# A change to a kernel

A Trainium2 kernel in raw Bass. Each change is traced through the code before it is run; then its result is given, and at the end why.

## The inputs

From the reference program:

~~~python
D_MODEL = 1024
BATCH = 1
SEQ = 512
DEPTH = 2
N_MIXERS = 2
N_A_LAYERS = (DEPTH + 1) // 2
N_B_LAYERS = DEPTH // 2
RMS_EPS = 1e-6
LRU_WIDTH = D_MODEL
LRU_HEADS = 4
LRU_BLOCK = LRU_WIDTH // LRU_HEADS
CONV_WIDTH = 4
LRU_C = 8.0
RWKV_HEAD = 64
RWKV_HEADS = D_MODEL // RWKV_HEAD
DECAY_LORA = 64
AAA_LORA = 64
GATE_LORA = 128
RWKV_GN_EPS = 64e-5
MEM_LEN = 256
MEM_HEADS = 4
MEM_HEAD_DIM = D_MODEL // MEM_HEADS
D_FF = 4 * D_MODEL
DEPTH_2 = 1
N_MEM = 256
EPS = 1e-6
HEAD_DIM = 64
DIL_PATTERNS = ((128, 1), (512, 4), (2048, 16))
N_GROUPS = len(DIL_PATTERNS)
ATTN_SLOTS = 4
ATTN_HEADS = N_GROUPS * ATTN_SLOTS
ATTN_WIDTH = ATTN_HEADS * HEAD_DIM
ATTN_OUT = ATTN_SLOTS * HEAD_DIM
ROT_DIM = HEAD_DIM // 4
ROPE_THETA = 500000.0
CONV_WIDTH_2 = 768
CONV_K = 3
MEM_HEAD_DIM_2 = 128
MEM_WIDTH = MEM_HEADS * MEM_HEAD_DIM_2
N_BRANCH = 3
IN_COLS = sum(IN_SIZES)
IN_SPLITS = tuple(int(c) for c in np.cumsum(IN_SIZES)[:-1])
N_EXPERT_GROUPS = 4
EXPERTS_PER_GROUP = 8
def setup_inputs(seed=0):
    out = dict(first_inputs(seed))
    for name, value in second_inputs(seed + 1).items():
        if name != "x":
            out[name + "_2"] = value
    return out
def setup_inputs(seed=0):
    import zlib
    import numpy as np
    out = dict(_drawn_inputs(seed))
    spreads = {}
    factors = {'a_gate_b': 7.372,
     'b_w1': 8.0,
     'b_w2': 8.0,
     'b_gn_b': 8.0,
     'g_mem_2': 8.0,
     'g_qn_attn_2': 8.0,
     'g_kn_attn_2': 8.0,
     'g_qn_mem_2': 8.0,
     'g_kn_mem_2': 8.0,
     'b_router_group_2': 33.897,
     'b_router_expert_2': 42.78,
     'g_ffn_2': 5.077}
    for name, (base, spread) in spreads.items():
        noise = np.random.default_rng([zlib.crc32(name.encode()), seed]).standard_normal(out[name].shape)
        drawn = base * np.exp(spread * noise) if base else spread * noise
        out[name] = __import__('jax').numpy.asarray(drawn.astype(out[name].dtype))
    for name, factor in factors.items():
        out[name] = (out[name] * factor).astype(out[name].dtype)
    return out
~~~

## The kernel

This version passes the check below. Parts that the changes do not touch are left out, as marked.

~~~python
from contextlib import ExitStack
import numpy as np
import concourse.bass as bass
from concourse import mybir
F32 = mybir.dt.float32
I32 = mybir.dt.int32
F32R = mybir.dt.float32r
U32 = mybir.dt.uint32
ALU = mybir.AluOpType
ACT = mybir.ActivationFunctionType
AX_X = mybir.AxisListType.X
P = 128
D = 1024
T = 512
DT = D // P
TT = T // P
# ... lines 17 to 23 left out
HD = 64
CH = 32
# ... lines 26 to 39 left out
    cols, at = {}, 0
# ... lines 41 to 64 left out
def constants():
    c = {r: np.zeros((P, w), np.float32) for r, w in CWIDTH.items()}
    def put(name, a):
        region, at, n = CCOL[name]
# ... lines 69 to 72 left out
    put("blk", (i[:, None] // HD == i[None] // HD))
    put("reset", (np.arange(T) % CH != 0)[None].repeat(P, 0))
    same = i[:, None] // CH == i[None] // CH
# ... lines 76 to 79 left out
    for h in (0, HD):
# ... lines 81 to 84 left out
    d = i % HD
# ... lines 86 to 102 left out
class Lin:
    def __init__(self, name, src, cols, k=D, kind="chan", evac="act", w=None, rows=TT,
# ... lines 105 to 112 left out
        self.after = after
        self.chunks, self.tiles = [], 0
        for c0 in range(0, cols, w):
# ... lines 116 to 118 left out
            self.tiles += -(-ww // P) if kind == "chan" else rows
        self.rows = rows
# ... lines 121 to 123 left out
SHARED = {
# ... lines 125 to 130 left out
    "rwkv_pair_by_vector": ["strict_ready", "power_turned", "inverse_started", "grams_masked",
                            "rb_kept", "inverse_ready"],
# ... lines 133 to 135 left out
    "rwkv_chunk_by_vector": ["u_ready", "state_summed", "state_ready", "wkv_added"],
    "rwkv_chunk_products": ["u_part_done", "state_part_done", "wkv_done"],
# ... lines 138 to 157 left out
def program(nc, a, out, phases, known):
    ctx = ExitStack()
    with ctx:
# ... lines 161 to 167 left out
        def mark(name, key, by=1):
            s = sem(name)
            given[GROUP.get(name, name)] += by
            assert (name, key) not in marked, (name, key)
            marked[name, key] = given[GROUP.get(name, name)]
            return s, by
        def at(name, key):
            if known is None:
                return sem(name), 1
            v = known[name, key]
            return at(*v) if isinstance(v, tuple) else (sem(name), v)
        def sb(name, shape, dt=F32):
            return ctx.enter_context(nc.sbuf_tensor(name, shape, dt))
        def both(name, shape, pieces=1):
# ... lines 182 to 189 left out
        A, AP = both("A", [P, 7 * 8, T], 7)
# ... lines 191 to 204 left out
        Pc = sb("Pc", [P, 8, T // CH])
        small = sb("small", [P, 256])
        eps_sb = sb("eps_sb", [P, 8])
        BK = ctx.enter_context(nc.psum_tensor("product_banks", [P, 4, T], F32))
        banks = [BK[:, i, :] for i in range(4)]
# ... lines 210 to 215 left out
        S2 = ctx.enter_context(nc.psum_tensor("score_banks", [P, 2, T], F32))
        B6 = ctx.enter_context(nc.psum_tensor("turn_bank", [P, T], F32))
# ... lines 218 to 244 left out
        def memory_plan(i, tag, after=None):
            lin(tag + "k", a.c_w_kv[i][:, 0:D], D, after=after)
            lin(tag + "v", a.c_w_kv[i][:, D:2 * D], D, kind="row", rows=MT, w=256)
# ... lines 248 to 279 left out
        if "C" in phases:
            wi = a.w_in_2[0]
            lin("ck", a.w_mem_kv_2[0][:, 0:512], 512)
            lin("cv", a.w_mem_kv_2[0][:, 512:1024], 512, kind="row", rows=MT, w=256)
# ... lines 284 to 287 left out
            lin("va", wi[:, 1536:2304], 768, kind="row", rows=TT, w=256)
# ... lines 289 to 295 left out
        by_name, tile0, chunk0, tiles, nchunk = {}, {}, {}, [], 0
# ... lines 297 to 309 left out
        def last_use(L, n):
            if L.kind == "gates":
                return L.name, 8 * n + 7
            if L.kind == "row":
                return L.name, (n + 1) * L.rows - 1
# ... lines 315 to 317 left out
        NU_, SIDE = 4 * TT, 3
# ... lines 319 to 341 left out
        for name, free in (("w_o", ("rb_kept", (TT - 1, 7))), ("cx", ("masked", (NU_ - 1, 2)))):
# ... lines 343 to 466 left out
        def side_by_side(pe, L, rhs, n, square):
            s, k_last = split0[L.name], L.kt - 1
            assert L.kt == L.kc
            banks_, weights = [], [weight_parts(s + t) for t in range(SIDE)]
            for k in range(L.kt):
                x_hi, x_lo = rhs(k)
                for t in range(SIDE):
                    if k == 0:
                        pe.wait_ge(*at("weights_split", s + t))
                        banks_.append(bank_for(pe, L.name, t))
                    pe.wait_ge(*at("high_part_ready", (n, k)))
                    hi, lo = weights[t]
                    pe.matmul(banks_[t][:, :], hi[:, k, :], x_hi, start=(k == 0), stop=False)
                    pe.matmul(banks_[t][:, :], lo[:, k, :], x_hi, start=False, stop=False)
# ... lines 481 to 483 left out
                for t in range(SIDE):
                    mm = pe.matmul(banks_[t][:, :], weights[t][0][:, k, :], x_lo, start=False,
# ... lines 486 to 504 left out
        def product_rows(pe, name, lhs, ready, then=lambda t: None):
            L = by_name[name]
            for n, (kg, c0, ww) in enumerate(L.chunks):
                w = slot_of(pe, name, n, L.kc, ww)
                for m in range(L.rows):
                    bank = bank_for(pe, name, n * L.rows + m)
# ... lines 511 to 515 left out
                    mm.then_inc(*mark("products_done", (name, n * L.rows + m)))
                    then(n * L.rows + m)
# ... lines 518 to 564 left out
        def branch_square(act, n, t, src, **kw):
# ... lines 566 to 569 left out
            dst = ACC if t == 0 else SQ[:, 1, :] if t == DT - 1 else S2[:, t % 2, :]
            nc.scalar.activation(dst, src, ACT.Square, **kw).then_inc(
                *mark("squares_ready", (n, t)))
        def branch_add(dve, n, t):
# ... lines 574 to 576 left out
            nc.vector.tensor_tensor(ACC, S2[:, t % 2, :], ACC, ALU.add).then_inc(
# ... lines 578 to 854 left out
        scores = S2.rearrange("p a (b m) -> p (a b) m", b=2)
# ... lines 856 to 865 left out
        def turned_act(act, tag, h, dt):
            for m in range(MT):
# ... lines 868 to 870 left out
                nc.scalar.activation(turned(h, m), (B6 if m == 0 else B7)[:, :], ACT.Copy).then_inc(
# ... lines 872 to 907 left out
        def mix_pe(pe, tag, h, dt):
            pe.wait_ge(*at("probs_normed", (tag, h)))
            pe.wait_ge(*at("products_read_by_act", (tag + "v", by_name[tag + "v"].tiles - 1)))
            for m in range(MT):
                if h:
                    pe.wait_ge(*at("turned_ready", (tag, h - 1, m)))
                for q in range(TT):
                    mm = pe.transpose((B6 if m == 0 else B7)[:, q * P:(q + 1) * P],
# ... lines 916 to 961 left out
        HNORM = [(half[:, 108 + j, :], M, "ones", P, pc("knm")) for j in range(4)] + \
                [(tile(16 + j), T, "ones", P, pc("qnm")) for j in range(4)] + \
                [(tile(j), T, "blk", HD, pc("qn")) for j in range(6)] + \
                [(tile(6 + j), T, "blk", HD, pc("kn")) for j in range(6)]
        HREADY = [("ck", j) for j in range(4)] + [("cq", j) for j in range(4)] + \
                 [("qa", j) for j in range(6)] + [("ka", j) for j in range(6)]
        def hnorm_act(act, lo, hi, between):
# ... lines 969 to 978 left out
            for i in range(lo, hi):
# ... lines 980 to 988 left out
                nc.scalar.activation(TMP[:, i % 2, 0:w], (B6, B7)[i % 2][:, 0:w], ACT.Sqrt,
                                     scale=1.0 / HNORM[i][3], bias=eps_col(EPS)).then_inc(
                    *mark("head_root", i))
        def hnorm_pe(pe, lo, first, last):
            for i in range(lo + first, lo + last + 1):
# ... lines 994 to 1001 left out
                pe.matmul((B6, B7)[i % 2][:, 0:w], cc(HNORM[i][2]), SQ[:, i % 2, 0:w],
# ... lines 1003 to 1033 left out
        def rope_pe(pe):
            for i in range(12):
# ... lines 1036 to 1039 left out
                pe.matmul((B6, B7)[i % 2][:, :], cc("rot"), tile(i), start=True, stop=True).then_inc(
                    *mark("rotated", i))
        def rope_dve(dve):
            dve.wait_ge(*at("sine_ready", 0))
            dve.wait_ge(*at("head_normed", 19))
            for i in range(12):
                dve.wait_ge(*at("rotated", i))
                nc.vector.tensor_tensor(TMP[:, i % 2, :], (B6, B7)[i % 2][:, :], tile(19),
# ... lines 1048 to 1055 left out
        def score_set(i):
            return [BK[:, 0, :], BK[:, 1, :], BK[:, 2, :]] if i % 2 == 0 else \
                [BK[:, 3, :], S2[:, 0, :], S2[:, 1, :]]
# ... lines 1059 to 1087 left out
        def dil_mix_pe(pe, i):
            s, n = UNITS[i]
            pe.wait_ge(*at("dil_normed", i))
            for f, blocks in enumerate(fills(n)):
# ... lines 1092 to 1096 left out
                bank = (B6, B7)[g % 2]
# ... lines 1098 to 1104 left out
            for k, (g, m) in enumerate(blocks):
                pe.wait_ge(*at("dil_turned_read", (i, k // 4)))
                h = 4 * g + s
                mm = pe.matmul(out_, VA[:, m, h * HD:(h + 1) * HD],
# ... lines 1109 to 1154 left out
        def dil_turn_act(act, i):
            s, n = UNITS[i]
            for f, blocks in enumerate(fills(n)):
# ... lines 1158 to 1162 left out
                nc.scalar.activation(unit_turned(i)[:, 4 * f * P:4 * f * P + w],
                                     (B6, B7)[g % 2][:, 0:w], ACT.Copy).then_inc(
# ... lines 1165 to 1343 left out
        def onehot_dve(dve, shifted, n, dst):
            v = TIEV[:, :, 0:n]
            link(dve, nc.vector.tensor_scalar(v, shifted, 0.0, None, ALU.is_equal))
            link(dve, nc.vector.tensor_tensor(
                v, v, cc("tie", 0, n)[:, None, :].broadcast_to([P, 4, n]), ALU.mult))
            link(dve, nc.vector.tensor_reduce(TIEM, v, AX_X, ALU.max))
            link(dve, nc.vector.tensor_tensor(dst, v, TIEM[:, :, None].broadcast_to([P, 4, n]),
                                              ALU.is_equal))
        def wide(v, n):
            return v[:, :, None].broadcast_to([P, 4, n])
        def route_dve(dve):
# ... lines 1355 to 1359 left out
            link(dve, nc.vector.tensor_tensor(
                LG, BK[:, 0, 0:144].rearrange("p (m n) -> p m n", m=4),
                BR[:, None, :].broadcast_to([P, 4, 36]), ALU.add))
# ... lines 1363 to 1367 left out
            link(dve, nc.vector.tensor_tensor(
                PROD, LG[:, :, 4:36].rearrange("p m (g e) -> p m g e", g=4),
                OG[:, :, :, None].broadcast_to([P, 4, 4, 8]), ALU.mult))
# ... lines 1371 to 1381 left out
            for k, o in enumerate((O1, O2)):
                link(dve, nc.vector.tensor_tensor(
                    OE[k], OG[:, :, :, None].broadcast_to([P, 4, 4, 8]),
                    o[:, :, None, :].broadcast_to([P, 4, 4, 8]), ALU.mult))
# ... lines 1386 to 1394 left out
            link(dve, nc.vector.tensor_copy(CNT, BK[:, 1, 128:160]))
# ... lines 1396 to 1403 left out
            ranks = BK[:, 1, 0:128].rearrange("p (m n) -> p m n", m=4)
            link(dve, nc.vector.tensor_scalar(OVER, ranks, float(CAP), float(CAP), ALU.is_ge,
                                              ALU.mult))
            link(dve, nc.vector.tensor_tensor(
                OVER, OVER, JUMP[:, None, :].broadcast_to([P, 4, 32]), ALU.mult))
            link(dve, nc.vector.tensor_tensor(
                DEST, ranks, cc("first")[:, None, :].broadcast_to([P, 4, 32]), ALU.add))
# ... lines 1411 to 1416 left out
            link(dve, nc.vector.tensor_tensor(
                CMP, BEND[:, None, :].broadcast_to([P, NX, NE]),
                cc("extra")[:, :, None].broadcast_to([P, NX, NE]), ALU.is_le))
            link(dve, nc.vector.tensor_reduce(BF_, CMP, AX_X, ALU.add))
            link(dve, nc.vector.tensor_scalar(BF_, BF_, float(P), cc("row"), ALU.mult, ALU.add))
            nc.vector.tensor_copy(wrow[:, 0:NX], BF_).then_inc(*mark("extras_known", 0))
        def route_act(act, prev):
# ... lines 1424 to 1429 left out
            for key, dst in (("h2", HR), ("xr", XR)):
                for m in range(TT):
                    for g in range(2):
                        act.wait_ge(*at("turned", (key, m, g)))
                        nc.scalar.activation(dst[:, m, g * 512:(g + 1) * 512],
                                             (B6, B7)[g][:, :], ACT.Copy).then_inc(
                            *mark("rows_ready", (key, m, g)))
        def turn_rows_pe(pe, src, key, ready):
            for m in range(TT):
                for g in range(2):
                    for r in ready(m, g):
                        pe.wait_ge(*at(*r))
                    for i in range(4):
                        mm = pe.transpose((B6, B7)[g][:, i * P:(i + 1) * P],
                                          src(4 * g + i)[:, m * P:(m + 1) * P], ident)
                    mm.then_inc(*mark("turned", (key, m, g)))
        def route_pe(pe):
# ... lines 1447 to 1449 left out
            for m in range(TT):
                for k in range(8):
                    pe.wait_ge(*at("normed_ready", ("h2", k)))
                    mm = pe.matmul(BK[:, 0, 36 * m:36 * m + 36], hn(k)[:, m * P:(m + 1) * P],
# ... lines 1454 to 1460 left out
            for m in range(TT):
                for k in range(m + 1):
                    pe.matmul(BK[:, 1, 32 * m:32 * m + 32], ones if k < m else cc("tri"),
                              OM[:, k, :], start=(k == 0), stop=(k == m))
            for k in range(TT):
                mm = pe.matmul(BK[:, 1, 128:160], ones, OM[:, k, :], start=(k == 0), stop=(k == 3))
# ... lines 1467 to 1555 left out
        def pair_turn_pe(pe, b):
# ... lines 1557 to 1561 left out
            for g in range(2):
                for i in range(4):
                    mm = pe.transpose((B6, B7)[g][:, i * P:(i + 1) * P],
                                      XS[b % 2][:, 4 * g + i:D:DT], ident)
            mm.then_inc(*mark("pair_rows_turned", b))
        def pair_product_pe(pe, kind, b):
            for h in range(halves(b)):
                unit_ready(pe, (kind, b, h))
            for k in range(8):
                for h in range(halves(b)):
                    r = slice(CAP * h, CAP * h + CAP)
                    mm = pe.matmul(BK[r, 0 if kind == "gate" else 1, :],
# ... lines 1574 to 1587 left out
        def pair_down_pe(pe, b):
# ... lines 1589 to 1591 left out
            for k in range(4):
                mm = pe.transpose(S2[:, 0, k * P:(k + 1) * P], HROW[b % 2][:, k:EF:EF // P], ident)
# ... lines 1594 to 1599 left out
            for n in range(2):
                for k in range(4):
                    for h in range(halves(b)):
                        r = slice(CAP * h, CAP * h + CAP)
                        mm = pe.matmul(BK[r, 2 + n, :],
# ... lines 1605 to 1618 left out
        def pair_rows_act(act, b):
# ... lines 1620 to 1622 left out
            for g in range(2):
                nc.scalar.activation(XT[b % 2][:, g * T:(g + 1) * T], (B6, B7)[g][:, :],
                                     ACT.Copy).then_inc(*mark("pair_rows_ready", (b, g)))
        def pair_silu_act(act, b):
# ... lines 1627 to 1629 left out
            nc.scalar.activation(HROW[b % 2][:, :], BK[:, 0, :], ACT.Silu).then_inc(
                *mark("silu_ready", b))
        def pair_out_act(act, b):
# ... lines 1633 to 1635 left out
            nc.scalar.activation(HT[b % 2], S2[:, 0, :], ACT.Copy).then_inc(
# ... lines 1637 to 1640 left out
            for n in range(2):
                nc.scalar.activation(YR[b % 2][:, n * T:(n + 1) * T], BK[:, 2 + n, :],
# ... lines 1643 to 1656 left out
        def experts_dve(dve):
            for b in range(len(PAIRS)):
                dve.wait_ge(*at("silu_ready", b))
                dve.wait_ge(*at("unit_used", ("up", b)))
                nc.vector.tensor_tensor(HROW[b % 2], BK[:, 1, :], HROW[b % 2], ALU.mult).then_inc(
# ... lines 1662 to 1774 left out
        W1T = flat[:, 2048:3072].rearrange("p (q t) -> p q t", q=8)
        W2 = flat[:, 3072:4096].rearrange("p (u q i) -> p u q i", u=2, q=8)
        ST = flat[:, 4096:6656].rearrange("p (s q i) -> p s q i", s=5, q=8)
# ... lines 1778 to 1787 left out
        VR = A[:, 40:48, :].rearrange("p (m a) t -> p m (a t)", m=TT)
        ROW = A[:, 16:24, :].rearrange("p (m a) t -> p m (a t)", m=4)
        U = ROW[:, 3, :].rearrange("p (u q i) -> p u q i", u=2, q=8)
# ... lines 1791 to 1813 left out
        def clear_scratch(act, piece):
            n = NROW // P // PIECES
            act.wait_ge(*at("zeros_set", 0))
            act.dma_start(xs_dram[piece * n * P:(piece + 1) * n * P, :]
                          .rearrange("(b p) n -> p b n", p=P),
                          LB.rearrange("p a t -> p (a t)")[:, None, :]
                          .broadcast_to([P, n, D])).then_inc(
                *mark("scratch_cleared", piece, 16))
        def take(act, name, dst, func, bias=None, n=8, rows=P):
            for j in range(n):
                ps = take_product(act, name, j)
                kw = {} if bias is None else {"bias": pc(bias, j)}
                nc.scalar.activation(dst(j), ps[0:rows, :], func, **kw).then_inc(
                    *mark("products_read_by_act", (name, j)))
        def rwkv_act(act, prev):
# ... lines 1829 to 1836 left out
            take(act, "w1", lambda j: LW[0:64, :], ACT.Tanh, n=1, rows=64)
# ... lines 1838 to 1842 left out
            take(act, "a1", lambda j: LB[0:64, 0, :], ACT.Copy, n=1, rows=64)
# ... lines 1844 to 1854 left out
            for j in range(8):
# ... lines 1856 to 1863 left out
                nc.scalar.activation(TMP[:, j % 2, :], (B6, B7)[j % 2][:, :], ACT.Sqrt).then_inc(
                    *mark("kk_root", j))
            for j in range(8):
# ... lines 1867 to 1877 left out
                nc.scalar.activation(Pc[:, j, :], tile(40 + j)[:, CH - 1:T:CH], ACT.Copy).then_inc(
                    *mark("chunk_decay_ready", j))
            for m in range(TT):
                for g in range(2):
# ... lines 1882 to 1884 left out
                    nc.scalar.activation(VR[:, m, g * 512:(g + 1) * 512],
                                         (B6, B7)[g][:, :], ACT.Copy).then_inc(
# ... lines 1887 to 1907 left out
            for j in range(8):
                take_value(act, "a1_", j)
            first_highs(act, "w_o")
            for j in range(8):
                high_part(act, ("y", j), high(j), tile(Y0 + j), [("products_read_by_dve", ("g2", j))])
            for j in range(8):
                ps = take_product(act, "w_o", j, ahead=(j < 7))
                branch_square(act, "l1o", j, ps[:, :])
                nc.scalar.activation(tile(40 + j), ps[:, :], ACT.Copy, scale=gain(1, 1)(j)).then_inc(
                    *mark("products_read_by_act", ("w_o", j)))
            norm_root(act, "l1o")
            weights_after(act, "w_o", 7)
        def rows_act(act, tl):
            for n in range(3):
                for g in range(2):
                    act.wait_ge(*at("turned", (tl, n, g)))
                    nc.scalar.activation(ROW[:, n, g * 512:(g + 1) * 512],
                                         (B6, B7)[g][:, :], ACT.Copy).then_inc(
                        *mark("rows_ready", (tl, n, g)))
        def gram_banks(q):
            return BK[:, 2 * (q % 2):2 * (q % 2) + 2, :]
        def square_bank(q):
            return heads2((B6, B7)[q % 2][:, 0:256])
        def out_bank(q):
            return (B6, B7)[q % 2][:, 256:512]
        def inverse_bank(q):
            return heads2(S2[:, q % 2, 0:256])
        def power(q):
            return POW[q % 2][q // 2 % 2]
        def inverse(q):
            return INV[q % 2][q // 2 % 2]
        def turned_power(q, level):
            return TURN[q % 2][(0, 1, 2, 1, 2)[level]]
        def gmask(part, n=1):
            return cc("gmask", part * P, n * P)[:, None, :].broadcast_to([P, 2, n * P])
        def head(n, q, u, tl):
            return tile(n + q)[64 * u:64 * u + 64, tl * P:(tl + 1) * P]
        def power_act(act, tl, q, level):
            act.wait_ge(*at("square_done", (tl, q, level)))
            if level == 1:
                act.wait_ge(*at("inverse_started", (tl, q)))
            nc.scalar.activation(power(q), square_bank(q), ACT.Copy).then_inc(
                *mark("power_ready", (tl, q, level)))
        def av_act(act, tl, q):
            act.wait_ge(*at("av_done", (tl, q)))
            nc.scalar.activation(tile(Y0 + q)[:, tl * P:(tl + 1) * P], out_bank(q)[:, 0:128],
                                 ACT.Copy)
            nc.scalar.activation(AV[q % 2], heads2(out_bank(q)[:, 128:256]), ACT.Copy).then_inc(
                *mark("av_ready", (tl, q)))
        def pair_out_rows_act(act, tl, q):
            act.wait_ge(*at("pair_done", (tl, q)))
            nc.scalar.activation(W2[:, :, q, :], heads2(out_bank(q)[:, 0:128]), ACT.Copy)
            nc.scalar.activation(W1T[:, q, :], out_bank(q)[:, 128:256], ACT.Copy).then_inc(
                *mark("w1_ready", (tl, q)))
        def gram_pe(pe, tl, q):
            if q >= 2:
# ... lines 1964 to 1969 stand in the diff
                        mm = pe.matmul(gram_banks(q)[:, u, (2 * j + i) * P:(2 * j + i + 1) * P],
                                       head(n, q, u, tl), head(r, q, u, tl),
                                       start=True, stop=True)
            mm.then_inc(*mark("grams_done", (tl, q)))
        def square_pe(pe, tl, q, level):
            pe.wait_ge(*at("power_turned", (tl, q, level - 1)))
            if level == 2:
                pe.wait_ge(*at("av_ready", (tl, q)))
            for u in range(2):
                mm = pe.matmul(square_bank(q)[:, u, :], turned_power(q, level - 1)[:, u, :],
                               power(q)[:, u, :], start=True, stop=True)
            mm.then_inc(*mark("square_done", (tl, q, level)))
        def inverse_pe(pe, tl, q, level):
            pe.wait_ge(*at("power_turned", (tl, q, level - 1)))
            if level > 2:
                pe.wait_ge(*at("inverse_ready", (tl, q, level - 1)))
            else:
                pe.wait_ge(*at("inverse_started", (tl, q)))
                if tl and q < 2:
                    pe.wait_ge(*at("wkv_added", (tl - 1, 1)))
            for u in range(2):
                mm = pe.matmul(inverse_bank(q)[:, u, :], turned_power(q, level - 1)[:, u, :],
                               inverse(q)[:, u, :], start=True, stop=True)
            mm.then_inc(*mark("inverse_product_done", (tl, q, level)))
        def av_pe(pe, tl, q):
            pe.wait_ge(*at("grams_masked", (tl, q)))
            pe.wait_ge(*at("power_ready", (tl, q, 1)))
            if q >= 2:
                pe.wait_ge(*at("w1_ready", (tl, q - 2)))
            for u in range(2):
                h = 2 * q + u
                v = VR[:, tl, h * 64:(h + 1) * 64]
                pe.matmul(out_bank(q)[:, 128 + 64 * u:192 + 64 * u], GM[q % 2][:, u, 0:128], v,
                          start=True, stop=True)
                mm = pe.matmul(out_bank(q)[64 * u:64 * u + 64, 0:128], v,
                               GM[q % 2][:, u, 128:256], start=True, stop=True)
            mm.then_inc(*mark("av_done", (tl, q)))
        def pair_end_pe(pe, tl, q):
            pe.wait_ge(*at("inverse_ready", (tl, q, 5)))
            if q < 6:
                pe.wait_ge(*at("power_ready", (tl, q + 2, 1)))
            for u in range(2):
                h = 2 * q + u
                X_ = inverse(q)[:, u, :]
                pe.matmul(out_bank(q)[:, u * 64:u * 64 + 64], X_, AV[q % 2][:, u, :],
                          start=True, stop=True)
                mm = pe.matmul(out_bank(q)[64 * u:64 * u + 64, 128:256],
                               ROW[:, 0, h * 64:(h + 1) * 64], X_, start=True, stop=True)
            mm.then_inc(*mark("pair_done", (tl, q)))
        def pairs_pe(pe, tl):
            for q0 in range(0, 8, 2):
                two = (q0, q0 + 1)
                for q in two:
                    square_pe(pe, tl, q, 1)
                for q in two if q0 < 6 else ():
                    gram_pe(pe, tl, q + 2)
# ... lines 2026 to 2039 left out
            dve.wait_ge(*at("grams_done", (tl, q)))
            nc.vector.tensor_tensor(power(q), gram_banks(q)[:, :, 0:128], gmask(0), ALU.mult).then_inc(
                *mark("strict_ready", (tl, q)))
        def turn_dve(dve, tl, q, level):
            dve.wait_ge(*(at("power_ready", (tl, q, level)) if level else at("strict_ready", (tl, q))))
            nc.vector.transpose(turned_power(q, level), power(q)).then_inc(
                *mark("power_turned", (tl, q, level)))
        def inverse_start_dve(dve, tl, q):
            dve.wait_ge(*at("strict_ready", (tl, q)))
            if q >= 4:
                dve.wait_ge(*at("pair_done", (tl, q - 4)))
            nc.vector.tensor_tensor(inverse(q), power(q), ident[:, None, :].broadcast_to([P, 2, P]),
                                    ALU.add).then_inc(*mark("inverse_started", (tl, q)))
        def keys_masked_dve(dve, tl, q):
            dve.wait_ge(*at("grams_done", (tl, q)))
            if q >= 2:
                dve.wait_ge(*at("av_done", (tl, q - 2)))
            nc.vector.tensor_tensor(GM[q % 2], gram_banks(q)[:, :, 256:512], gmask(2, 2),
                                    ALU.mult).then_inc(*mark("grams_masked", (tl, q)))
        def outputs_masked_dve(dve, tl, q):
            if tl and q < 2:
                dve.wait_ge(*at("wkv_done", (tl - 1, 1)))
            nc.vector.tensor_tensor(RB[:, 2 * q:2 * q + 2, :], gram_banks(q)[:, :, 128:256], gmask(1),
                                    ALU.mult).then_inc(*mark("rb_kept", (tl, q)))
        def inverse_dve(dve, tl, q, level):
            dve.wait_ge(*at("inverse_product_done", (tl, q, level)))
            if level == 2:
                dve.wait_ge(*at("inverse_started", (tl, q)))
            else:
                dve.wait_ge(*at("inverse_ready", (tl, q, level - 1)))
            nc.vector.tensor_tensor(inverse(q), inverse_bank(q), inverse(q), ALU.add).then_inc(
                *mark("inverse_ready", (tl, q, level)))
        def pair_begin_dve(dve, tl, two):
            for q in two:
                strict_dve(dve, tl, q)
            for q in two:
                turn_dve(dve, tl, q, 0)
            for q in two:
                inverse_start_dve(dve, tl, q)
        def pairs_dve(dve, tl):
            for q0 in range(0, 8, 2):
                two, ahead = (q0, q0 + 1), q0 < 6
                for q in two:
                    turn_dve(dve, tl, q, 1)
                if ahead:
                    pair_begin_dve(dve, tl, (q0 + 2, q0 + 3))
                for level in (2, 3, 4):
                    for q in two:
                        turn_dve(dve, tl, q, level)
                    for q in two:
                        inverse_dve(dve, tl, q, level)
                    if ahead and level < 4:
                        keys_masked_dve(dve, tl, q0 + level)
                    elif ahead:
                        outputs_masked_dve(dve, tl, q0 + 2)
                for q in two:
# ... lines 2096 to 2134 stand in the diff
                for u in range(2):
                    pe.matmul(out_of(q, u), U[:, u, q, :], RB[:, 2 * q + u, :], start=True,
                              stop=False)
                for c in range(4):
                    for u in range(2):
                        mm = pe.matmul(out_of(q, u)[:, c * CH:(c + 1) * CH],
                                       ST[64 * u:64 * u + 64, (tl * 4 + c) % 5, q, :],
                                       head(RT_, q, u, tl)[:, c * CH:(c + 1) * CH],
                                       start=False, stop=(c == 3))
                        if q == 7 and c == 3:
                            mm.then_inc(*mark("wkv_done", (tl, u)))
# ... lines 2146 to 2168 stand in the diff
                dve.wait_ge(*at("wkv_done", (tl, u)))
                y = A[64 * u:64 * u + 64, Y0:Y0 + 8, tl * P:(tl + 1) * P]
                for g in range(2):
                    ins = nc.vector.tensor_tensor(
                        y[:, 4 * g:4 * g + 4, :],
                        S2[64 * u:64 * u + 64, g, :].rearrange("p (q t) -> p q t", q=4),
                        y[:, 4 * g:4 * g + 4, :], ALU.add)
                ins.then_inc(*mark("wkv_added", (tl, u)))
        def rwkv_pe(pe):
            def kk_sum(j):
                pe.wait_ge(*at("kk_square", j))
                if j >= 2:
                    pe.wait_ge(*at("kk_root", j - 2))
                pe.matmul((B6, B7)[j % 2][:, :], cc("blk"), SQ[:, j % 2, :], start=True,
                          stop=True).then_inc(*mark("kk_summed", j))
            norm_sum(pe, "l1n")
            for m, (i, name) in enumerate(MIX):
                ready = (lambda m: lambda k: [("mix_ready", (m, k))])(m)
                rhs = (lambda m: lambda k: mixbuf(m, k))(m)
                if m in MIX_PARTS:
                    ready, rhs = low_ready(("mix", m)), MIX_PARTS[m]
                first = {"r": "r", "w": "w1", "k": "k_", "a": "a1", "v": "v_", "g": "g1"}[name]
                product(pe, first, rhs, ready, then=kk_sum if name == "v" else lambda t: None)
                if name == "w":
                    product(pe, "w2", lambda k: LW[0:64, :],
                            lambda k: [("products_read_by_act", ("w1", 0))])
                if name == "a":
                    product(pe, "a2", lambda k: LB[0:64, 0, :],
                            lambda k: [("products_read_by_act", ("a1", 0))])
            for j in range(8):
                pe.wait_ge(*at("bonus_raw", j))
                pe.wait_ge(*at("kk_root", 7))
                if j >= 2:
                    pe.wait_ge(*at("bonus_ready", j - 2))
                pe.matmul((B6, B7)[j % 2][:, :], cc("blk"), SQ[:, j % 2, :], start=True,
                          stop=True).then_inc(*mark("bonus_summed", j))
            turn_pe(pe, 16, lambda g: [("bonus_ready", 7)], None, "v")
            pe.wait_ge(*at("tilde_ready", 7))
            for q in (0, 1):
                gram_pe(pe, 0, q)
            for tl in range(TT):
                rows_pe(pe, tl)
                pe.wait_ge(*at("rows_ready", (tl, 2, 1)))
                pairs_pe(pe, tl)
                for c in range(4):
                    chunk_pe(pe, tl, c)
                    if tl == TT - 1:
                        norm_sum(pe, "a1_m", 2 * c, 2 * c + 1, width=M)
                if tl < TT - 1:
                    for q in (0, 1):
                        gram_pe(pe, tl + 1, q)
                y_pe(pe, tl)
            gn_pe(pe)
            product(pe, "w_o", parts(0, 8), low_ready("y"))
            branch_sum(pe, "l1o")
# ... lines 2224 to 2231 stand in the diff
                        pe.wait_ge(*at("rows_ready", ("v", TT - 1, g)))
                    for i in range(4):
                        mm = pe.transpose((B6, B7)[g][:, i * P:(i + 1) * P],
                                          tile(src + 4 * g + i)[:, tl * P:(tl + 1) * P], ident)
                    mm.then_inc(*mark("turned", (tl, n, g)))
        def turn_pe(pe, src, ready, _, key):
            for m in range(TT):
                for g in range(2):
                    for r in ready(g):
                        pe.wait_ge(*at(*r))
                    if m:
                        pe.wait_ge(*at("rows_ready", (key, m - 1, g)))
                    for i in range(4):
                        mm = pe.transpose((B6, B7)[g][:, i * P:(i + 1) * P],
                                          tile(src + 4 * g + i)[:, m * P:(m + 1) * P], ident)
                    mm.then_inc(*mark("turned", (key, m, g)))
        def rwkv_dve(dve):
            nc.vector.tensor_scalar(comp[:, 0:48], pc("mu", 0, 48), -1.0, 1.0, ALU.mult, ALU.add)
            nc.vector.memset(H[:, :, 3:4], 0.0)
            link(dve, nc.vector.tensor_scalar(comp[:, 48:56], pc("k_a", 0, 8), -1.0, 1.0, ALU.mult,
                                              ALU.add))
            nc.vector.memset(small[:, 255:256], 0.0).then_inc(*mark("complements_ready", 0))
            norm_apply(dve, "l1n", xt, hn, gain(1, 0))
            for m, (i, name) in enumerate(MIX):
                for t in range(8):
                    dve.wait_ge(*at("normed_ready", ("l1n", t)))
                    dve.wait_ge(*at("mix_started", (m, t)))
                    nc.vector.scalar_tensor_tensor(out=mixbuf(m, t), in0=H[:, t, 3:3 + T],
                                                   scalar=pc("mu", i * 8 + t), in1=mixbuf(m, t),
                                                   op0=ALU.mult, op1=ALU.add).then_inc(
                        *mark("mix_ready", (m, t)))
                for t in range(8) if m in MIX_PARTS else ():
                    hi, lo = MIX_PARTS[m](t)
                    low_part(dve, (("mix", m), t), lo, mixbuf(m, t), hi)
            dve.wait_ge(*at("products_done", ("g1", 0)))
            dve.wait_ge(*at("loaded_conB", 0))
            for j in range(8):
                dve.wait_ge(*at("products_read_by_act", ("k_", j)))
                nc.vector.tensor_scalar(tile(48 + j), tile(8 + j), pc("k_k", j), None,
                                        ALU.mult).then_inc(*mark("kk_raw", j))
            dve.wait_ge(*at("products_read_by_act", ("g1", 0)))
            for j in range(8):
                link(dve, nc.vector.tensor_scalar(RS[:, :], tile(32 + j), pc("k_a", j),
                                                  comp[:, 48 + j:49 + j], ALU.mult, ALU.add))
                nc.vector.tensor_tensor(tile(8 + j), tile(8 + j), RS[:, :], ALU.mult).then_inc(
                    *mark("k_ready", j))
                dve.wait_ge(*at("kk_root", j))
                s = TMP[:, j % 2, :]
                link(dve, nc.vector.tensor_scalar(s, s, 1e-12, None, ALU.max))
                link(dve, nc.vector.reciprocal(s, s))
                nc.vector.tensor_tensor(tile(48 + j), tile(48 + j), s, ALU.mult).then_inc(
                    *mark("kk_ready", j))
                dve.wait_ge(*at("kk_ready", j))
                nc.vector.tensor_tensor(tile(32 + j), tile(32 + j), tile(48 + j), ALU.mult).then_inc(
                    *mark("b_ready", j))
            dve.wait_ge(*at("products_read_by_act", ("v_", 7)))
            for j in range(8):
                link(dve, nc.vector.tensor_tensor_scan(tile(40 + j), cc("reset"), tile(24 + j), 0.0,
                                                       ALU.mult, ALU.add))
                nc.vector.tensor_tensor(tile(24 + j), tile(40 + j), tile(24 + j),
                                        ALU.subtract).then_inc(*mark("log_decay_ready", j))
            def bonus(j):
                dve.wait_ge(*at("bonus_summed", j))
                nc.vector.tensor_tensor(hn(j), (B6, B7)[j % 2][:, :], tile(16 + j), ALU.mult).then_inc(
                    *mark("bonus_ready", j))
            for j in range(8):
                if j >= 2:
                    dve.wait_ge(*at("bonus_summed", j - 2))
                dve.wait_ge(*at("kk_summed", 7))
                dve.wait_ge(*at("k_ready", j))
                nc.vector.scalar_tensor_tensor(out=SQ[:, j % 2, :], in0=tile(j),
                                               scalar=pc("r_k", j), in1=tile(8 + j),
                                               op0=ALU.mult, op1=ALU.mult).then_inc(
                    *mark("bonus_raw", j))
                if j:
                    bonus(j - 1)
            bonus(7)
            for j in range(8):
                dve.wait_ge(*at("b_ready", j))
                dve.wait_ge(*at("decays_ready", (j, 0)))
                nc.vector.scalar_tensor_tensor(out=tile(48 + j), in0=tile(48 + j), scalar=-1.0,
                                               in1=tile(24 + j), op0=ALU.mult, op1=ALU.mult).then_inc(
                    *mark("a_tilde", j))
                dve.wait_ge(*at("decays_ready", (j, 1)))
                nc.vector.tensor_tensor(tile(32 + j), tile(32 + j), TMP[:, j % 2, :], ALU.mult)
                nc.vector.tensor_tensor(tile(8 + j), tile(8 + j), TMP[:, j % 2, :], ALU.mult)
                dve.wait_ge(*at("chunk_decay_ready", j))
# ... lines 2319 to 2325 stand in the diff
            for q in (0, 1):
                outputs_masked_dve(dve, 0, q)
            for tl in range(TT):
                pairs_dve(dve, tl)
                for c in range(4):
                    chunk_dve(dve, tl, c)
                if tl == TT - 1:
                    memory_norm(dve, "a1_")
                else:
                    pair_begin_dve(dve, tl + 1, (0, 1))
                    for q in (0, 1):
                        keys_masked_dve(dve, tl + 1, q)
                y_dve(dve, tl)
                if tl < TT - 1:
                    for q in (0, 1):
                        outputs_masked_dve(dve, tl + 1, q)
            gn_dve(dve)
            for t in range(1, DT - 1):
                branch_add(dve, "l1o", t)
            norm_add_parts(dve, "l1o", arena(40), lambda t: ("products_read_by_act", ("w_o", t)),
                           "a1_n", gain(1, 2), 40)
        def gn_pe(pe):
            for j in range(8):
                pe.wait_ge(*at("wkv_added", (TT - 1, 1)))
                if j >= 2:
                    pe.wait_ge(*at("y_centred", j - 2))
                pe.matmul((B6, B7)[j % 2][:, :], cc("blk"), tile(Y0 + j), start=True,
                          stop=True).then_inc(*mark("y_summed", j))
            keys_pe(pe, "a1_")
            for j in range(8):
                pe.wait_ge(*at("y_square", j))
                pe.wait_ge(*at("y_centred", 7))
                if j >= 2:
                    pe.wait_ge(*at("y_root", j - 2))
                pe.matmul((B6, B7)[j % 2][:, :], cc("blk"), SQ[:, j % 2, :], start=True,
                          stop=True).then_inc(*mark("y_square_summed", j))
            values_pe(pe, "a1_")
            product(pe, "g2", lambda k: LB[:, 1, :], lambda k: [])
        def gn_act(act):
            def square(j):
                act.wait_ge(*at("y_centred", j))
                if j >= 2:
                    act.wait_ge(*at("y_square_summed", j - 2))
                else:
                    act.wait_ge(*at("wkv_added", (TT - 1, 1)))
                nc.scalar.activation(SQ[:, j % 2, :], tile(Y0 + j), ACT.Square).then_inc(
                    *mark("y_square", j))
            square(0)
            square(1)
            for j in range(8):
                take_key(act, "a1_", j)
            for j in range(8):
                if 1 <= j < 7:
                    square(j + 1)
                act.wait_ge(*at("y_square_summed", j))
                if j >= 2:
                    act.wait_ge(*at("y_normed", j - 2))
                nc.scalar.activation(TMP[:, j % 2, :], (B6, B7)[j % 2][:, :], ACT.Sqrt,
                                     scale=1.0 / HD, bias=eps_col(GN_EPS)).then_inc(
                    *mark("y_root", j))
        def gn_dve(dve):
            for j in range(8):
                dve.wait_ge(*at("y_summed", j))
                dve.wait_ge(*at("wkv_added", (TT - 1, 1)))
                nc.vector.scalar_tensor_tensor(out=tile(Y0 + j), in0=(B6, B7)[j % 2][:, :],
                                               scalar=-1.0 / HD, in1=tile(Y0 + j),
# ... lines 2392 to 2432 left out
        def _(pool):
# ... lines 2434 to 2463 left out
            if "C" in phases:
# ... lines 2465 to 2470 left out
                pos = a.positions_2.broadcast_to([P, T])
# ... lines 2472 to 2475 left out
            if "D" in phases:
# ... lines 2477 to 2484 left out
                pool.dma_start(BR[:, 0:4], a.b_router_group_2.broadcast_to([P, 4])).then_inc(
                    *mark("loaded_router_bias", 0, 16))
                pool.dma_start(BR[:, 4:36], a.b_router_expert_2.broadcast_to([P, 32])).then_inc(
# ... lines 2488 to 2608 left out
~~~

## The check

Each version is built for the chip and then run in the instruction-level simulator with its race detector on. The run must end, and the outputs must be finite and agree with the reference within bounds. A version can fail by a data race, a semaphore race, a deadlock, NaN or inf, wrong values, a read of memory that it has not written, or a refusal by the build. The simulator fills memory that was never written with NaN and refuses most reads of bytes that still belong to an earlier tile.

## Change 1, to the kernel above

~~~diff
--- before.py
+++ after.py
@@ -1964,6 +1964,7 @@
                 pe.wait_ge(*at("rb_kept", (tl, q - 2)))
             elif tl:
                 pe.wait_ge(*at("rb_kept", (tl - 1, q + 6)))
+                pe.wait_ge(*at("state_ready", (4 * tl, 1)))
             for j, n in enumerate((BT_, KT_)):
                 for i, r in enumerate((AT_, RT_)):
                     for u in range(2):
@@ -2096,39 +2097,51 @@
                     inverse_dve(dve, tl, q, 5)
                 if ahead:
                     outputs_masked_dve(dve, tl, q0 + 3)
+        def four(g):
+            return range(4 * g, 4 * g + 4)
+        def u_part_bank(g):
+            banks_ = (S2, BK[:, 2:4, :])[g]
+            return banks_[:, :, 0:256].rearrange("p u (q i) -> p u q i", q=4)
+        def state_bank(g):
+            return BK[:, g, 0:256].rearrange("p (q i) -> p q i", q=4)
         def chunk_pe(pe, tl, c):
             n = tl * 4 + c
             r0 = CH * c
             rows = slice(r0, r0 + CH)
             pe.wait_ge(*at("w1_ready", (tl, 7)))
-            pe.wait_ge(*at("state_ready", n))
-            if c:
-                pe.wait_ge(*at("u_ready", n - 1))
-            for q in range(8):
-                for u in range(2):
-                    mm = pe.matmul(S2[rows, u, q * 64:(q + 1) * 64],
-                                   W1T[64 * u:64 * u + 64, q, rows], ST[64 * u:64 * u + 64, n % 5, q, :],
-                                   start=True, stop=True)
-            mm.then_inc(*mark("u_part_done", n))
-            for q in range(8):
-                for u in range(2):
-                    h = 2 * q + u
-                    pe.matmul(B6[64 * u:64 * u + 64, q * 64:(q + 1) * 64],
-                              ROW[rows, 2, h * 64:(h + 1) * 64], VR[rows, tl, h * 64:(h + 1) * 64],
-                              start=(q == 0), stop=False, skip_group_check=True,
-                              tile_position=(r0, 64 * u))
-            pe.wait_ge(*at("u_ready", n))
-            for q in range(8):
-                for u in range(2):
-                    h = 2 * q + u
-                    mm = pe.matmul(B6[64 * u:64 * u + 64, q * 64:(q + 1) * 64],
-                                   ROW[rows, 1, h * 64:(h + 1) * 64], U[rows, u, q, :],
-                                   start=False, stop=True, skip_group_check=True,
-                                   tile_position=(r0, 64 * u))
-            mm.then_inc(*mark("state_part_done", n))
+            pe.wait_ge(*at("rb_kept", (tl, 7)))
+            for g in range(2):
+                pe.wait_ge(*at("state_ready", (n, g)))
+                if c:
+                    pe.wait_ge(*at("u_ready", (n - 1, g)))
+                for q in four(g):
+                    for u in range(2):
+                        mm = pe.matmul(u_part_bank(g)[rows, u, q % 4, :],
+                                       W1T[64 * u:64 * u + 64, q, rows],
+                                       ST[64 * u:64 * u + 64, n % 5, q, :], start=True, stop=True)
+                mm.then_inc(*mark("u_part_done", (n, g)))
+            for g in range(2):
+                for q in four(g):
+                    for u in range(2):
+                        h = 2 * q + u
+                        pe.matmul(state_bank(g)[64 * u:64 * u + 64, q % 4, :],
+                                  ROW[rows, 2, h * 64:(h + 1) * 64],
+                                  VR[rows, tl, h * 64:(h + 1) * 64],
+                                  start=(q % 4 == 0), stop=False, skip_group_check=True,
+                                  tile_position=(r0, 64 * u))
+            for g in range(2):
+                pe.wait_ge(*at("u_ready", (n, g)))
+                for q in four(g):
+                    for u in range(2):
+                        h = 2 * q + u
+                        mm = pe.matmul(state_bank(g)[64 * u:64 * u + 64, q % 4, :],
+                                       ROW[rows, 1, h * 64:(h + 1) * 64], U[rows, u, q, :],
+                                       start=False, stop=True, skip_group_check=True,
+                                       tile_position=(r0, 64 * u))
+                mm.then_inc(*mark("state_part_done", (n, g)))
         def y_pe(pe, tl):
             pe.wait_ge(*at("rb_kept", (tl, 7)))
-            pe.wait_ge(*at("u_ready", 4 * tl + 3))
+            pe.wait_ge(*at("u_ready", (4 * tl + 3, 1)))
             def out_of(q, u):
                 return S2[64 * u:64 * u + 64, q // 4, (q % 4) * P:(q % 4 + 1) * P]
             for q in range(8):
@@ -2146,23 +2159,24 @@
         def chunk_dve(dve, tl, c):
             n = tl * 4 + c
             rows = slice(CH * c, CH * c + CH)
-            dve.wait_ge(*at("u_part_done", n))
             dve.wait_ge(*at("w1_ready", (tl, 7)))
             if tl:
                 dve.wait_ge(*at("wkv_done", (tl - 1, 1)))
-            nc.vector.tensor_tensor(U[rows, :, :, :].rearrange("p u q i -> p u (q i)"),
-                                    S2[rows, :, :],
-                                    W2[rows, :, :, :].rearrange("p u q i -> p u (q i)"), ALU.add).then_inc(
-                *mark("u_ready", n))
-            dve.wait_ge(*at("state_part_done", n))
-            dve.wait_ge(*at("state_ready", n))
-            new = ST[:, (n + 1) % 5, :, :]
-            nc.vector.tensor_tensor(new, B6.rearrange("p (q i) -> p q i", q=8),
-                                    ST[:, n % 5, :, :], ALU.add).then_inc(
-                *mark("state_summed", n))
-            dve.wait_ge(*at("state_summed", n))
-            nc.vector.tensor_tensor(new, new, Pc[:, :, n:n + 1].broadcast_to([P, 8, HD]),
-                                    ALU.mult).then_inc(*mark("state_ready", n + 1))
+            for g in range(2):
+                dve.wait_ge(*at("u_part_done", (n, g)))
+                nc.vector.tensor_tensor(U[rows, :, 4 * g:4 * g + 4, :], u_part_bank(g)[rows],
+                                        W2[rows, :, 4 * g:4 * g + 4, :], ALU.add).then_inc(
+                    *mark("u_ready", (n, g)))
+            for g in range(2):
+                dve.wait_ge(*at("state_part_done", (n, g)))
+                dve.wait_ge(*at("state_ready", (n, g)))
+                new = ST[:, (n + 1) % 5, 4 * g:4 * g + 4, :]
+                nc.vector.tensor_tensor(new, state_bank(g), ST[:, n % 5, 4 * g:4 * g + 4, :],
+                                        ALU.add).then_inc(*mark("state_summed", (n, g)))
+                dve.wait_ge(*at("state_summed", (n, g)))
+                nc.vector.tensor_tensor(new, new, Pc[:, 4 * g:4 * g + 4, n:n + 1]
+                                        .broadcast_to([P, 4, HD]), ALU.mult).then_inc(
+                    *mark("state_ready", (n + 1, g)))
         def y_dve(dve, tl):
             dve.wait_ge(*at("av_ready", (tl, 7)))
             for u in range(2):
@@ -2224,8 +2238,6 @@
         def rows_pe(pe, tl):
             for n, src in enumerate((AT_, BT_, KT_)):
                 for g in range(2):
-                    if tl:
-                        pe.wait_ge(*at("state_ready", 4 * tl))
                     if n:
                         pe.wait_ge(*at("rows_ready", (tl, n - 1, g)))
                     elif tl == 0:
@@ -2319,7 +2331,9 @@
                 nc.vector.tensor_tensor(tile(j), tile(j), tile(40 + j), ALU.mult).then_inc(
                     *mark("tilde_ready", j))
             dve.wait_ge(*at("turned", ("v", TT - 1, 1)))
-            nc.vector.memset(ST[:, 0, :, :], 0.0).then_inc(*mark("state_ready", 0))
+            for g in range(2):
+                nc.vector.memset(ST[:, 0, 4 * g:4 * g + 4, :], 0.0).then_inc(
+                    *mark("state_ready", (0, g)))
             pair_begin_dve(dve, 0, (0, 1))
             for q in (0, 1):
                 keys_masked_dve(dve, 0, q)
~~~

### Trace

1. The diff, hunk by hunk.
- gram_pe: for `tl > 0`, `q < 2`, adds a wait on `state_ready (4*tl, 1)`; gram banks are BK0-1 (q even) and BK2-3 (q odd).
- New helpers: `u_part_bank(0)` is S2 banks 0-1, `u_part_bank(1)` is BK2-3, columns 0:256, shape [P,2,4,64]; `state_bank(g)` is BK bank g, columns 0:256, shape [P,4,64].
- chunk_pe: adds a wait on `rb_kept (tl,7)`; u parts, state products and keys split by g; the state product moves from B6 to BK0 and BK1; `start=(q % 4 == 0)`.
- y_pe: key becomes `u_ready (4*tl+3, 1)`.
- chunk_dve: two u adds, two state sums, two decay multiplies, keys `(n, g)`.
- rows_pe: the wait on `state_ready 4*tl` is removed.
- rwkv_dve: the ST memset splits into two, marking `state_ready (0, g)`.

2. Semaphore counts. `rwkv_chunk_by_vector` groups u_ready, state_summed, state_ready, wkv_added, all incremented by VectorE. `rwkv_chunk_products` groups u_part_done, state_part_done, wkv_done, all by TensorE. Vector order: memsets give 1, 2; chunk 0 gives u_ready 3, 4, state_summed (0,0) 5, state_ready (1,0) 6, then 7, 8. The Trainium skill, "PSUM — Partial Sum Buffer", states that the VectorE queue is strict FIFO and that matmuls start and complete in program order. One producer per counter makes every threshold name one increment. Keys waited on: `state_ready (n,g)` for n 0..15 and `(4*tl,1)` for 4, 8, 12, all marked (marks run 0..16). `u_ready (n-1,g)` only when c > 0.

3. Deadlock? PE chunk n waits `rb_kept (tl,7)`, marked at the end of pairs_dve's q0 = 4 trip (`outputs_masked_dve(dve, tl, q0 + 3)`), before any chunk_dve. PE then: state_ready (n,0), u part 0, state_ready (n,1), u part 1, key products, u_ready (n,0), state part 0, u_ready (n,1), state part 1. DVE: u_part_done (n,0), (n,1), state_part_done (n,0), (n,1). Each wait points backward along this chain. gram_pe(tl+1, q) waits `state_ready (4tl+4, 1)`, the last mark of chunk_dve(tl,3), which needs only chunk_pe(tl,3), issued earlier. No cycle forms.

4. First writes of a tile into BK0-3 (c = 0). The earlier readers are strict_dve, keys_masked_dve and outputs_masked_dve on gram banks 6 (BK0-1) and 7 (BK2-3). At q0 = 4 the DVE order is strict 6, 7, keys 6, 7, outputs 6, outputs 7. The last marks `rb_kept (tl,7)` on the shared group `rwkv_pair_by_vector`, and chunk_pe's new wait covers all six. The q0 = 6 trip has `ahead` false and reads no gram bank. S2's earlier reader is inverse_dve level 5 for q = 6, 7; pair_end_pe waits `inverse_ready (tl,q,5)` and `w1_ready (tl,7)` follows pair_done. Closed by those two waits.

5. Bank overlap inside a chunk. While DVE reads S2 (u add g = 0), PE writes BK2-3, then BK0-1. While DVE reads BK2-3 (g = 1), PE writes BK0-1. While DVE reads BK0 (state sum g = 0), PE writes BK1. All pairs are different banks. Within the u part, u = 0 (row tile 0) and u = 1 (row tile 64) go to different banks through the `u` axis, for both g.

6. Middle trip, n = 5 (tl 1, c 1). The u part for g = 0 overwrites S2 after `u_ready (4,0)`; g = 1 overwrites BK2-3 after `u_ready (4,1)`. Key products overwrite BK0 and BK1, last read by state sums (4,0) and (4,1). PE has by then waited `state_ready (5,0)` and `(5,1)`, each marked by a multiply issued after `wait_ge(state_summed (4,g))`. Can PE write S2 at n = 5 while DVE still reads BK1 for (4,1)? Yes, and the banks differ. For c = 0, n = 4, `state_ready (4,g)` covers the same reads.

7. Accumulation bits. For g: q%4 = 0, u = 0 starts on partitions 0-63 of BK g, u = 1 starts on 64-127. The PSUM page gives the cleared region as the whole bank on the quadrants written, so the two starts do not disturb each other. q%4 = 1..3 write columns 64-255 with bits clear and overwrite. The second pass, `start=False`, finds all bits set and adds. The u-part starts touch S2 and BK2-3 only, so no start lands in BK0 or BK1 between the passes. Each group has its own bank, so the start at q = 4 clears nothing of q = 0..3.

8. Shapes and values. u add: out `U[rows,:,4g:4g+4,:]` [32,2,4,64], PSUM input [32,2,4,64], W2 slice the same; three free dims, one PSUM input, start partitions 0/32/64/96 equal on all operands. Head q sits at slot q%4 of group q//4 on both sides. State sum: [128,4,64] each. `Pc[:, 4g:4g+4, n:n+1]` broadcasts to [128,4,64], n up to 15 within T//CH = 16. Only columns 0:256 and the written `rows` are read, all produced in the same chunk. ST slots: n = 15 reads 0, writes 1. The multiply waits `state_summed`, the sum waits `state_ready (n,g)`, so same-engine reads are fenced. Both memsets sit after the `turned ("v",3,1)` wait and together cover ST[:,0].

9. Grams of the next tile. gram (tl+1, 0) writes BK0-1 and gram (tl+1, 1) BK2-3. The new wait is the last DVE mark of chunk 4tl+3 on the counter that also holds both u adds and both sums. y_pe writes S2 after `u_ready (4tl+3,1)`, which follows `(4tl+3,0)` on that counter; every U half is thereby written.

10. The removed wait in rows_pe. B6 is no longer read by chunk_dve. Its last readers before rows_pe(tl) are power_act and pair_out_rows_act for q = 6, 7 on ScalarE, ending in `w1_ready (tl-1,7)`, which chunk_pe waited on. ROW[:,0:3] is rewritten by rows_act after `turned (tl,n,g)`, a PE mark later than all chunk matmuls that read ROW. PE also passed `state_ready (4tl,1)` in gram_pe(tl,0), issued before rows_pe(tl), so the removed order survives.

11. Last tile. `norm_sum(pe,"a1_m",...)` between chunks: its bank is in lines left out. gn_pe writes B6 after `wkv_added (3,1)`, later on DVE than all chunk reads. keys_pe reuses BK after that same wait in PE order. The side list at lines 341-343 pairs "w_o" with `rb_kept (3,7)`, which now precedes chunk use of BK. The "w_o" product itself is issued after gn_pe, so PE has passed `wkv_added`; what that entry gates is in lines left out.

12. Weighing. No printed line shows a fault. The riskiest new accesses are the chunk writes into BK0-3 against the gram reads, closed by `pe.wait_ge(*at("rb_kept", (tl, 7)))`, and the next grams against the chunk reads, closed by `state_ready (4 * tl, 1)`. Residual risk lies in the unprinted norm_sum bank and bank bookkeeping, which would show as a race. The forecast is a pass.

Verdict before the run: it passes the check (chance of passing: 80 in 100).

### Result

The version passed the check. It also gave the right result on a Trainium2 chip.

## Why change 1 passed

A near version failed with a data race:

~~~text
PsumBankConflict: PSUM bank conflict (core 0): PE WRITE(score_banks) and the earlier PE WRITE(score_banks) both use PSUM bank 4, partitions 0-31, and nothing orders them: the earlier instruction is PE instruction #3727 and engine PE is only synchronized with PE instructions through #3726. PSUM collision: two Tensor Engine matmuls from different row tiles (stationary operands at SBUF partitions 0 and 64, tiling mode 64x32) write the same PSUM bank quadrant (partitions 0-31 and 0-31) without ordering. The PE array runs different row tiles of one tiling mode concurrently; on trn2 this is NRT error 1004 (PSUM_COLLISION) at 4 or more fp32 columns per matmul and silently wrong sums at 1-2 columns. [cut]
~~~

From that version to this one:

~~~diff
--- before.py
+++ after.py
@@ -2101,5 +2101,6 @@
             return range(4 * g, 4 * g + 4)
         def u_part_bank(g):
-            return S2[:, g, :].rearrange("p (u q i) -> p u q i", u=2, q=4)
+            banks_ = (S2, BK[:, 2:4, :])[g]
+            return banks_[:, :, 0:256].rearrange("p u (q i) -> p u q i", q=4)
         def state_bank(g):
             return BK[:, g, 0:256].rearrange("p (q i) -> p q i", q=4)
~~~

The easiest place to break was the PSUM layout of the u part in `chunk_pe`. Its inner loop alternates `u`, and the stationary operand `W1T[64 * u:64 * u + 64, q, rows]` starts at SBUF partition 0 for u = 0 and 64 for u = 1. These are two row tiles, writing the same output partitions `rows`, with no wait between them.

The rule is in the Trainium skill, "PSUM — Partial Sum Buffer": different row tiles may not access one bank at the same time, and software has to keep them apart. The message agrees.

In the near version `S2[:, g, :].rearrange("p (u q i) -> p u q i", u=2, q=4)` folded `u` into the columns (2 × 4 × 64 = 512) of one bank. That matches the message: `score_banks`, bank 4, partitions 0-31, stationary operands at 0 and 64. #3727 is likely the u = 0 matmul of chunk 0, and the later write its u = 1 neighbour. Each matmul writes 64 columns, above the message's threshold of 4 for error 1004.

Here `banks_ = (S2, BK[:, 2:4, :])[g]` keeps `u` as the bank axis, as `S2[rows, u, ...]` did before the change. Borrowing BK2-3 is ordered by the waits on `rb_kept (tl, 7)` and `state_ready (4 * tl, 1)`; dropping them is not run.

The trace in hindsight. The forecast was right. Step 5 decided it: u = 0 and u = 1 "go to different banks through the `u` axis", the property the near version lacked. Step 12 ranked the gram-bank reuse as riskiest instead.

Step 10 has one false phrase: B6's last readers are "for q = 6, 7". `square_bank` and `out_bank` use `(B6, B7)[q % 2]`, so q = 6 reads B6 and q = 7 reads B7; `w1_ready (tl-1,7)` closes it all the same.

Step 2's values assume a counter starting at zero; the two groups it names are printed whole. Steps 4 and 11 rested on left-out lines. The pass settles step 11's doubts about `norm_sum`'s bank and the "w_o" entry: no race was reported.

To carry over. When matmul outputs are re-laid in PSUM, check for each pair of matmuls of one tiling mode whose stationary operands start at different SBUF partitions that they write different banks or quadrants, or have a wait or an explicit drain between them. When a bank is borrowed to achieve that, find the wait on its last reader in both directions.
